# Two transformer layers with windowed attention, Fourier mixing and a gated feed-forward

A Trainium2 kernel in Tile, and a series of changes to it. Each change is traced through the code, then its result is given.

The kernel keeps the 1280-token state in `self.X` and runs two layers, each with input projection, attention, Fourier mixing, output projection and a gated feed-forward network. Precision is kept by splitting operands into a high and a low part, and the up-projection forms each 2 x 2 block product from seven products, with operands laid out by `prenorm` in `self.G`. Work is written as Python generators, and `mix` interleaves them at build time by always stepping the one with the lowest share done, returning when all have ended. Tiles come from tagged pools with few slots (`tmp` 5, `raw` 4, `w` 8), and the two large arenas `ar0` and `ar1` have one slot each. The framework adds the semaphores: an instruction waits for the earlier-traced accesses it conflicts with, except that two TensorE instructions get queue order only, and a slot is released after all accesses of its tile.

## The inputs

The reference program's inputs, by name, type and shape:

~~~text
x: float32 [1, 1024, 1024]
c: float32 [1, 1024]
ctx: float32 [1, 256, 1024]
c_ctx: float32 [1024]
w_ada: float32 [2, 1024, 6144]
b_ada: float32 [2, 6144]
norm_pre_mix: float32 [2, 1024]
norm_post_mix: float32 [2, 1024]
norm_pre_ffn: float32 [2, 1024]
norm_post_ffn: float32 [2, 1024]
w_in: float32 [2, 1024, 1280]
w_out: float32 [2, 1024, 1024]
w_fourier: float32 [2, 8, 64, 64]
sink: float32 [2, 8]
w_gate: float32 [2, 1024, 2816]
w_up: float32 [2, 1024, 2816]
w_down: float32 [2, 2816, 1024]
~~~

## The kernel

This version passes the check below. Parts that the changes do not touch are left out, as marked.

~~~python
from itertools import chain
import numpy as np
import concourse.bacc as bacc
import concourse.bass as bass
import concourse.tile as tile
from concourse import mybir
from concourse.bass_utils import run_bass_kernel_spmd
F32 = mybir.dt.float32
F32R = mybir.dt.float32r
BF16 = mybir.dt.bfloat16
F16 = mybir.dt.float16
I32 = mybir.dt.int32
AF = mybir.ActivationFunctionType
ALU = mybir.AluOpType
AX = mybir.AxisListType
L = 2
P = 128
D = 1024
KD = D // P
S = 1024
C = 256
T = C + S
BW = 640
HD = 64
NB = S // P
HID = 2816
KH_ = HID // P
NP = KH_ // 2
PAIRS = [(0, 4), (4, 8), (8, 11)]
HB = BW // 2
AHEAD = 4
KEPT = 8
EPS = 1e-6
NEG = -1e30
# ... lines 35 to 78 left out
def layout(inputs):
# ... lines 80 to 107 left out
    return o
def mix(*parts):
    live = [[g, 0, n] for g, n in parts]
    while live:
        p = min(live, key=lambda e: e[1] / e[2])
        c = next(p[0], StopIteration)
        if c is StopIteration:
            live.remove(p)
        else:
            p[1] += 1 if c is None else c
def run(*gens):
    for g in gens:
        for _ in g:
            pass
def steps(gen, n):
    for _ in range(n):
        next(gen, None)
def part(gen, n):
    for _ in range(n):
        if next(gen, StopIteration) is StopIteration:
            return
        yield
GRAIN = 0.6
ATT = (216, 184)
FILL = (160, 123)
def cost(m, k, w):
    return m * k * 3 * w / 2400
def units(gen, n):
    return part(gen, n), n
class Pair:
    def __init__(self, net, l, ctx, n, g, u, qs):
        self.net, self.nc, self.l, self.n, self.g, self.u, self.qs = net, net.nc, l, n, g, u, qs
        self.q0 = P * n if ctx else C + P * n
        self.k0, self.k1 = (0, 0) if ctx else (max(n - 1, 0), min(n + 2, NB))
        self.w = P * (self.k1 - self.k0)
        for blk in range(1 if ctx else (C + P * self.k1 - 1) // BW + 1):
            assert (l, blk, 0) in net.ready and (l, blk, 1) in net.ready
        self.kts = [2 + k for k in range(self.k0, self.k1)] + [0, 1]
        self.turns = (len(self.kts) + 1) // 2
        self.ng = net.sm.tile([P, 2], F32, tag="ng", name="ng")
        self.su = net.sm.tile([P, 2], F32, tag="su", name="su")
        self.pp, self.pt, self.pv = [], [], None
    def score(self, h):
        net, nc, w, g, n = self.net, self.nc, self.w, self.g, self.n
        s = net.sc.tile([P, 1024], F32, tag="sc", name="score")
# ... lines 153 to 173 left out
        if h == 1:
            self.out = net.qsp.tile([P, 2, P], F32, tag="pvl", name="pvl")
            nc.vector.reciprocal(self.out[:, 0].rearrange("p (h d) -> p h d", h=2), self.su[:].unsqueeze(2).broadcast_to([P, 2, HD]))
    def turn(self, j):
        net, nc = self.net, self.nc
        tp = net.ps.tile([P, 512], F32, tag="ps", name="tp")
# ... lines 180 to 189 left out
    def value(self, j):
        net, nc = self.net, self.nc
        if j == 0:
            self.pv = net.ps.tile([P, 384], F32, tag="ps", name="pv")
        n, ph, pl = self.pt[j]
        for i in range(n):
            k = 2 * j + i
            for e, pt in enumerate((ph, pl)):
                nc.tensor.matmul(self.pv[:, 0:256], net.V[:, self.kts[k], self.g, :], pt[:, 256 * i:256 * i + 256],
                                 start=(k == 0 and e == 0), stop=(k == len(self.kts) - 1 and e == 1))
    def finish(self):
        net, nc, pv = self.net, self.nc, self.pv
        m = 2 * self.g + self.u
        nc.tensor.transpose(pv[:, 256:384], self.out[:, 0], net.ident)
        t = self.out[:, 1]
        for o in range(2):
            a, b = slice(HD * o, HD * o + HD), slice(HD - HD * o, P - HD * o)
            c = slice(P * o, P * o + P)
            nc.scalar.copy(t[a, :], pv[b, c])
            nc.vector.tensor_tensor(t[a, :], pv[a, c], t[a, :], op=ALU.add)
        nc.vector.tensor_tensor(net.X[:, m, self.q0:self.q0 + P], t, pv[:, 256:384], op=ALU.mult)
        net.ready.add((self.l, self.q0 // P, m))
class Net:
    def __init__(self, tc, pools, io):
# ... lines 214 to 216 left out
        self.X = one.tile([P, KD, T], F32, name="X")
        self.arena = [None, None]
        self.new_arena(0)
        self.A = one.tile([P, 8 * BW + 4], F32, name="A")
        self.PTX = one.tile([P, 512], F32R, name="PTX")
# ... lines 222 to 231 left out
        self.cst = one.tile([P, NCONST - 2 * P], F32, name="cst")
        self.bf = one.tile([P, 3 * P], BF16, name="bf")
        self.half = one.tile([P, KD, 2, 2], F32, name="half")
        self.cT = one.tile([P, KD, 32], F32, name="cT")
        cin = one.tile([P, KD, 2], F32, name="cin")
        self.bada = one.tile([P, L, 48], F32, name="bada")
        self.gain = one.tile([P, L, 4, KD], F32, name="gain")
        self.bf1 = one.tile([P, P], BF16, name="bf1")
        self.sink = one.tile([P, L, 8], BF16, name="sink")
        self.mhalf = one.tile([P, 8], F32, name="mhalf")
        self.mod = [one.tile([P, 3, KD, 2, 2], F32, name=f"mod{l}") for l in range(L)]
        self.scl = [one.tile([P, 4, KD, 2], F32, name=f"scl{l}") for l in range(L)]
        self.fsc = [one.tile([P, 2, KD, 2], F32, name=f"fsc{l}") for l in range(L)]
        self.fpow = [one.tile([P, 2, 1], I32, name=f"fpow{l}") for l in range(L)]
        self.sp = [one.tile([P, 2, 2 * NP], I32, name=f"sp{l}") for l in range(L)]
        self.pe = one.tile([P, 2 * NP], I32, name="pe")
        self.ss = one.tile([P, 2, 2 * NP], F32, name="ss")
        self.dss = one.tile([P, KD * len(PAIRS)], F32, name="dss")
        self.dmax = one.tile([P, 1], F32, name="dmax")
        self.he = one.tile([P, 2, NP], I32, name="he")
        self.dn = [one.tile([P, NP], F32, name=f"dn{i}") for i in range(2)]
        self.dback = [one.tile([P, 2, 1], I32, name=f"dback{i}") for i in range(2)]
        self.inv = [one.tile([P, 2 * NP], F32, name=f"inv{l}") for l in range(L)]
# ... lines 255 to 262 left out
        sink = self.tmp.tile([P, L, 8], F32, tag="t", name="sink0")
        nc.sync.dma_start(sink[:], io["sink"])
        msk = self.tmp.tile([P, 2 * P], F32, tag="t", name="msk")
# ... lines 266 to 271 left out
        cv = self.tmp.tile([P, P], F32, tag="t", name="cv")[0:16, :]
        nc.sync.dma_start(cv, io["cvec"])
        nc.scalar.activation(cv, cv, AF.Silu)
        nc.sync.dma_start(self.cs[:].rearrange("h j (r n) -> (h j r) n", n=P), cv)
        nc.vector.tensor_copy(self.bf[:, 0:P], self.ident)
        nc.vector.memset(self.bf1[:], 1.0)
        nc.vector.memset(self.sink[:], 0.0)
        for i in range(3):
            row = slice(32 * i, 32 * i + 1)
            nc.vector.tensor_copy(self.sink[row], sink[row])
            if i < 2:
                nxt = slice(32 * i + 32, 32 * i + 33)
                part = self.tmp.tile([P, L, 8], BF16, tag="t", name="part")
                nc.vector.tensor_copy(part[nxt], sink[nxt])
                nc.vector.tensor_tensor(sink[nxt], sink[nxt], part[nxt], op=ALU.subtract)
                if i == 0:
                    nc.vector.tensor_copy(part[64:65], sink[64:65])
                    nc.vector.tensor_tensor(sink[64:65], sink[64:65], part[64:65], op=ALU.subtract)
        nc.vector.tensor_copy(self.bf[:, P:3 * P], msk[:])
    def turn_to(self, l):
        self.H, g = self.arena[l % 2], self.new_arena(1 - l % 2)
        self.KHI = [g[:, T * i:T * i + T] for i in range(2)]
        self.KLO = [g[:, 2 * T + T * i:2 * T + T * i + T] for i in range(2)]
        self.V = g[:, 4 * T:6 * T].rearrange("p (t g d) -> p t g d", g=2, d=P)
        self.PT = [g[:, 6 * T + 512 * i:6 * T + 512 * i + 512] for i in range(5)]
        self.PT.append(self.PTX[:])
    def new_arena(self, i):
        self.arena[i] = self.ar[i].tile([P, 16 * BW], F32R, tag="arena", name=f"arena{i}")
        return self.arena[i]
    def both(self, arena, c0=0, c1=BW):
        return lambda k: tuple(arena[:, BW * (2 * k + i) + c0:BW * (2 * k + i) + c1] for i in range(2))
    def segs(self, a, b):
        r = []
        if a < C:
            r.append((a, min(b, C), 1))
        if b > C:
            r.append((max(a, C), b, 0))
        return r
    def regions(self, w, narrow):
        if not narrow:
            yield 0, w, *self.psum(w)
            return
        h = w // 2 if w > 512 else w
        for a in range(0, w, h):
            t = self.ps.tile([P, 512], F32, tag="ps", name="accn")
            yield a, a + h, t[:, 0:h], [(t[:, 0:h], 0, h)]
    def psum(self, w):
        t = self.sc.tile([P, 1024], F32, tag="sc", name="acc")
        if w > 512:
            h = w // 2
            return t[:, 512 - h:512 + h], [(t[:, 512 - h:512], 0, h), (t[:, 512:512 + h], h, w)]
        return t[:, 0:w], [(t[:, 0:w], 0, w)]
    def weight(self, src, w=1024):
        nc = self.nc
        raw = self.raw.tile([P, 1024], F32, tag="raw", name="raw")
        nc.sync.dma_start(raw[:, 0:w], src)
        hi = self.w.tile([P, 1024], F32R, tag="w", name="hi")
        lo = self.w.tile([P, 1024], F32R, tag="w", name="lo")
        nc.scalar.copy(hi[:, 0:w], raw[:, 0:w])
        nc.vector.tensor_tensor(lo[:, 0:w], raw[:, 0:w], hi[:, 0:w].bitcast(F32), op=ALU.subtract)
        return hi, lo
    def power(self, out, bits, shift, top):
        nc, one, n = self.nc, float(1 << 23), bits.shape[1]
        e = self.pe[:, 0:n]
        nc.vector.tensor_scalar(e, bits, shift, None, op0=ALU.logical_shift_right)
        nc.vector.tensor_scalar(out[:, 0], e, -one, top * one, op0=ALU.mult, op1=ALU.add)
        nc.vector.tensor_scalar(out[:, 1], e, one, (254 - top) * one, op0=ALU.mult, op1=ALU.add)
    def scales(self, l, a, b):
        nc = self.nc
        ps = self.ps.tile([P, 2 * NP], F32, tag="ps", name="wsum")[:, 0:b - a]
        for j in range(2):
            nc.tensor.matmul(ps, self.ones, self.ss[:, j, a:b], start=(j == 0), stop=(j == 1))
        self.power(self.sp[l][:, :, a:b], ps.bitcast(I32), 24, 204)
    def load(self, l, i):
        raw = [self.raw.tile([P, 1024], F32, tag="raw", name="raw") for _ in range(2)]
        for j in range(2):
            self.nc.sync.dma_start(raw[j][:], self.io[("wgate", "wup")[i % 2]][l, i // 2 + NP * j])
        return raw
    def norms(self, l):
        n = 2 * AHEAD
        for i in range(2 * NP):
            raw = self.load(l, i)
            for j in range(2):
                self.nc.scalar.activation(raw[j][:], raw[j][:], AF.Square, accum_out=self.ss[:, j, i:i + 1])
            if i + 1 in (n, 2 * NP):
                self.scales(l, 0 if i < n else n, i + 1)
            yield 1
    WIDE = (1024, 512, 1024, 1024)
    def copy(self, l, i, j, n):
        return self.wc[l, i // 2, i % 2, j].rearrange("p (e n) -> p e n", e=2)[:, :, 0:n]
    def sums(self, l, i, raw, out, keep):
        nc = self.nc
        s = self.sp[l][:, 0, i:i + 1].bitcast(F32)
        def parts(j, src):
            hi, lo = out(j)
            nc.scalar.activation(hi, src, AF.Copy, scale=s)
            nc.vector.scalar_tensor_tensor(lo, src, s, hi, op0=ALU.mult, op1=ALU.subtract)
            if keep:
                to = self.copy(l, i, j, self.WIDE[j])
                nc.scalar.dma_start(to[:, 0], hi)
                nc.sync.dma_start(to[:, 1], lo)
        q = slice(0, 512), slice(512, 1024)
        a11, a12, a21, a22 = raw[0][:, q[0]], raw[0][:, q[1]], raw[1][:, q[0]], raw[1][:, q[1]]
        parts(0, raw[0][:])
        parts(1, a22)
        yield
        nc.vector.tensor_tensor(a22, a21, a22, op=ALU.add)
        nc.vector.tensor_tensor(a21, a11, a21, op=ALU.subtract)
        nc.vector.tensor_tensor(a11, a22, a11, op=ALU.subtract)
        nc.vector.tensor_tensor(a12, a12, a11, op=ALU.subtract)
        parts(2, raw[0][:])
        yield
        parts(3, raw[1][:])
        yield
    def ahead(self, l):
        def out(j):
            t = self.w.tile([P, 2, 1024], F16, tag="w", name="wa")
            return [t[:, e, 0:self.WIDE[j]] for e in range(2)]
        for i in range(2 * AHEAD):
            yield from self.sums(l, i, self.load(l, i), out, True)
    def wino(self, l, i):
        tiles = [self.w.tile([P, 2048], F16, tag="w", name="ww") for _ in range(4)]
        def out(j):
            return [tiles[j][:, 1024 * e:1024 * e + self.WIDE[j]] for e in range(2)]
        if i >= 2 * AHEAD:
            run(self.sums(l, i, self.load(l, i), out, False))
        else:
            for j in (0, 2, 3, 1):
                n = self.WIDE[j]
                self.nc.sync.dma_start(tiles[j][:].rearrange("p (e n) -> p e n", e=2)[:, :, 0:n], self.copy(l, i, j, n))
        return [(tiles[j], 512 * c) for j, c in ((0, 0), (0, 1), (3, 0), (1, 0), (3, 1), (2, 0), (2, 1))]
    def gemm(self, jobs, x, n):
        t = 0
        for k in range(n):
            xh, xl = x(k)
            ks = slice(P * k, P * k + P)
            for parts, (hi, lo) in jobs:
                for i, (wt, xt) in enumerate(((hi, xh), (lo, xh), (hi, xl))):
                    for ps, a, b in parts:
                        self.nc.tensor.matmul(ps, wt[:, ks], xt[:, a:b],
# ... lines 412 to 417 left out
    def ada(self, l, units, ahead, spare):
# ... lines 419 to 421 left out
        def load():
            if todo:
                u, q = todo.pop(0)
                if spare:
                    raw = spare.pop(0)
                else:
                    raw = self.raw.tile([P, 1024], F32, tag="raw", name="wada")[:].rearrange("p (k n) -> p k n", k=2)
                self.loaded = nc.sync.dma_start(raw, self.io["wada0"][u, q].rearrange("p (k n) -> p k n", k=2))
                raws.append(raw)
        def finish(u, t):
            p2 = self.ps.tile([P, 8], F32, tag="ps", name="ada2")
            for f in range(4):
                nc.tensor.matmul(p2[:, 2 * f:2 * f + 2], t[:, P * f:P * f + P],
                                 self.cst[:, SEL0:SEL0 + 2], start=True, stop=True)
            a, u4 = u // 4, u % 4
            ks = slice(2 * u4, 2 * u4 + 2)
            m = self.mod[l][:, a, ks]
            bias = self.bada[:, l, 4 * u:4 * u + 4].rearrange("p (k w) -> p k w", k=2)
            nc.vector.tensor_tensor(m, p2[:].rearrange("p (k w j) -> p k w j", k=2, w=2),
                                    bias.unsqueeze(3).broadcast_to([P, 2, 2, 2]), op=ALU.add)
            self.factors(l, a, ks)
        for n in ahead:
            for _ in range(n):
                load()
            yield 0
        for u in units:
            ps = self.ps.tile([P, 512], F32, tag="ps", name="ada")
# ... lines 449 to 457 left out
            t = self.tmp.tile([P, 512], F32, tag="t", name="adat")
            nc.scalar.copy(t[:], ps[:])
            yield 0
            finish(u, t)
            yield 0.5
    def nj(self, l, a):
        return 1 if l == L - 1 and a > 0 else 2
    def factors(self, l, a, ks):
        nj = self.nj(l, a)
        nc, s, m = self.nc, self.scl[l][:, :, :, 0:nj], self.mod[l][:, a, ks, :, 0:nj]
        def gains(n):
            return self.gain[:, l, n, ks].unsqueeze(2).broadcast_to([P, ks.stop - ks.start, nj])
        if a == 0:
            nc.vector.scalar_tensor_tensor(s[:, 0, ks], m[:, :, 1], 1.0, gains(0), op0=ALU.add, op1=ALU.mult)
        elif a == 1:
            nc.vector.tensor_tensor(s[:, 1, ks], m[:, :, 0], gains(1), op=ALU.mult)
        else:
            nc.vector.scalar_tensor_tensor(s[:, 2, ks], m[:, :, 0], 1.0, gains(2), op0=ALU.add, op1=ALU.mult)
            nc.vector.tensor_tensor(s[:, 3, ks], m[:, :, 1], gains(3), op=ALU.mult)
    def highest(self, col):
        nc = self.nc
        m = self.sm.tile([P, 1], F32, tag="mx", name="hx")
        ps = self.ps.tile([P, P], F32, tag="ps", name="fps")
        nc.tensor.matmul(ps[0:1, :], col, self.ident, start=True, stop=True)
        nc.vector.tensor_reduce(m[0:1, :], ps[0:1, :], axis=AX.X, op=ALU.max)
        ps = self.ps.tile([P, 8], F32, tag="ps", name="fps")
        nc.tensor.matmul(ps[:, 0:1], self.ones[0:1, :], m[0:1, :], start=True, stop=True)
        return ps[:, 0:1]
    def ffn_scale(self, l):
# ... lines 487 to 489 left out
        m = self.sm.tile([P, 4], F32, tag="fm", name="fm")
# ... lines 491 to 500 left out
    def modulation(self, l, parts):
        nc, part = self.nc, self.half
        for a in parts:
            nj = self.nj(l, a)
            for h in range(2):
                c = [self.qsp.tile([P, 512], F32, tag="qs", name="c") for _ in range(nj)]
                for j in range(nj):
                    nc.sync.dma_start(c[j][:], self.cs[h, j].unsqueeze(0).broadcast_to([P, 512]))
                for k in range(KD):
                    for w in range(2):
                        raw = self.tmp.tile([P, 512], F32, tag="t", name="wm")
                        nc.sync.dma_start(raw[:], self.io["wada"][l, a, h, k][:, 512 * w:512 * w + 512])
                        b = 16 * a + 2 * k + w
                        for j in range(nj):
                            t = raw if j == nj - 1 else self.tmp.tile([P, 512], F32, tag="t", name="junk")
# ... lines 516 to 522 left out
    def stats(self, src, w, key):
        nc = self.nc
        s = self.rp.tile([P, BW], F32, tag="r", name="ssq")
        for k in range(KD):
            if k == 0:
                nc.scalar.activation(s[:, 0:w], src(k), AF.Square)
            else:
                t = self.tmp.tile([P, BW], F32, tag="t", name="sq")
# ... lines 531 to 535 left out
        ps = self.ps.tile([P, 8], F32, tag="ps", name="nps")
        for t in range(n):
            nc.tensor.matmul(ps[:, t:t + 1], s[:, P * t:P * t + P], self.ones[:, 0:1], start=True, stop=True)
        m = self.sm.tile([P, 8], F32, tag="nm", name="nm")
        r = self.sm.tile([P, 8], F32, tag="nr", name="nr")
        e = self.sm.tile([P, 8], F32, tag="ne", name="ne")
# ... lines 542 to 551 left out
    def spread(self, key, w):
        nc = self.nc
        r = self.rs.pop(key)
        ps = self.sc.tile([P, 1024], F32, tag="sc", name="rps")
        for t in range(w // P):
            nc.tensor.transpose(ps[:, P * t:P * t + P], r[:, t:t + 1].broadcast_to([P, P]), self.ident)
        rr = self.rp.tile([P, BW], F32, tag="r", name="r")
        nc.scalar.copy(rr[:, 0:w], ps[:, 0:w])
        return rr
    def xstats(self, a, b, key):
        return self.stats(lambda k: self.X[:, k, a:b], b - a, key)
    def scaled(self, l, which, a, b, key):
        yield
        yield
        r = self.spread(key, b - a)
        yield
        for k in range(KD):
            self.scale(self.scl[l][:, 0], a, b, r, k, self.X[:, k, a:b])
            yield
    def scale(self, scl, a, b, r, k, out, src=None):
        src = self.X[:, k, a:b] if src is None else src
        for s0, s1, j in self.segs(a, b):
            c = slice(s0 - a, s1 - a)
            self.nc.vector.scalar_tensor_tensor(out[:, c], src[:, c], scl[:, k, j:j + 1], r[:, c],
                                                op0=ALU.mult, op1=ALU.mult)
    def shifted(self, l, a, b, k, t, arena):
        hh, hl = self.both(arena)(k)
        for s0, s1, j in self.segs(a, b):
            c = slice(s0 - a, s1 - a)
            sh = self.mod[l][:, 0, k, 0, j:j + 1]
            self.nc.scalar.activation(hh[:, c], t[:, c], AF.Identity, bias=sh)
            self.nc.vector.scalar_tensor_tensor(hl[:, c], t[:, c], sh, hh[:, c].bitcast(F32),
                                                op0=ALU.add, op1=ALU.subtract)
    def operands(self, l, a, b):
        for k in range(KD):
            self.shifted(l, a, b, k, self.X[:, k, a:b], self.arena[l % 2])
            yield 0.1
    def prenorm(self, l, a, b, key, G):
# ... lines 590 to 593 left out
        def parts(k, c, src):
            n = src.shape[1] // h
            src = src.rearrange("p (c n) -> p c n", c=n)
            hi, lo = (G[:, k, e, c:c + n, 0:h] for e in range(2))
            nc.scalar.copy(hi, src)
            nc.vector.tensor_tensor(lo, src, hi, op=ALU.subtract)
        for k in range(KD // 2):
            u = []
            for m in (k, k + KD // 2):
                t = self.tmp.tile([P, BW], F32, tag="t", name="hn")[:, 0:w]
# ... lines 604 to 619 left out
    def postnorm(self, l, which, a, b, done=None, share=False, y=None):
        nc = self.nc
        w = b - a
        src = self.io["xin"] if l == 0 and which == 0 else self.xs
        x = lambda k: self.X[:, k, a:b]
        y = y or x
        yield from self.stats(y, w, "post")
        r = self.spread("post", w)
        for k in range(KD):
            res = self.tmp.tile([P, BW], F32, tag="t", name="res")[:, 0:w]
            nc.sync.dma_start(res, src[:, k, a:b])
            self.scale(self.scl[l][:, 1 + 2 * which], a, b, r, k, x(k), y(k))
            eng = nc.gpsimd if share and k % 2 == 0 else nc.vector
            eng.tensor_tensor(x(k), res, x(k), op=ALU.add)
            if done:
                done(k, a, b)
            yield
    def inproj(self, l, blk, order, narrow=False):
        b0, b1 = BW * blk, BW * blk + BW
        for mt in order:
            a = C if (l == 1 and blk == 0 and mt >= 2) else b0
            w = b1 - a
            wt = self.weight(self.io["win"][l, mt])
            for r0, r1, ps, parts in self.regions(w, narrow and mt != 1):
                yield from self.gemm([(parts, wt)], self.both(self.H, a - b0 + r0), KD)
                self.evac(mt, ps, a + r0, a + r1)
            self.ready.add((l, blk, mt))
    def inproj0(self, tiles, weights, out):
        jobs = [([(ps, a + u, a + v) for a, _, _, parts in o for ps, u, v in parts], w) for o, w in zip(out, weights)]
        yield from self.gemm(jobs, self.both(self.H), KD)
        for mt, o in zip(tiles, out):
            for a, b, ps, _ in o:
                self.evac(mt, ps, a, b)
            self.ready.add((0, 0, mt))
    def evac(self, mt, ps, a, b):
        nc = self.nc
        w = b - a
        if mt == 0:
            kr = self.tmp.tile([P, BW], F32, tag="t", name="kr")
# ... lines 659 to 667 left out
        elif mt == 1:
            vt = self.tmp.tile([P, BW], F32, tag="t", name="vt")
            nc.scalar.copy(vt[:, 0:w], ps)
            for i0 in range(0, w // P, 4):
                n = min(4, w // P - i0)
                p2 = self.ps.tile([P, 512], F32, tag="ps", name="vps")
# ... lines 674 to 683 left out
    def rope(self, dst, ps, a, b):
        nc = self.nc
        for s0, s1, j in self.segs(a, b):
# ... lines 687 to 692 left out
            sw = self.tmp.tile([P, BW], F32, tag="t", name="sw")
# ... lines 694 to 697 left out
    def queries(self, l, ctx, n, g):
# ... lines 699 to 703 left out
        qs = self.qsp.tile([P, 4, P], F32R, tag="qs", name="qs")
# ... lines 705 to 710 left out
    def attn(self, l, blocks):
        units = [(c, n, g, u) for c, n in blocks for g in range(2) for u in range(2)]
        qs = {}
        def prepare(i):
            if i < len(units) and units[i][3] == 0:
                qs[units[i][:3]] = self.queries(l, *units[i][:3])
        prepare(0)
        before = None
        for i, un in enumerate(units + [None]):
# ... lines 720 to 739 left out
            before = now
    def split(self, hi, lo, src):
        self.nc.scalar.copy(hi, src)
        self.nc.vector.tensor_tensor(lo, src, hi.bitcast(F32), op=ALU.subtract)
    def fourier(self, l):
# ... lines 745 to 748 left out
        wf = self.tmp.tile([P, 512], F32, tag="t", name="wf")
        nc.sync.dma_start(wf[:], self.io["wfour"][l].rearrange("p q d -> p (q d)"))
        wcol = self.sm.tile([P, 4, 2], F32, tag="wcol", name="wcol")
        ucol = self.sm.tile([P, 4, 2], F32, tag="ucol", name="ucol")
        def fold(p):
# ... lines 754 to 764 left out
            jk = self.tmp.tile([P, 256], F32, tag="t", name="junk")
# ... lines 766 to 770 left out
        for i, c0 in ((0, CC0), (1, SS0)):
            ps = self.ps.tile([P, 512], F32, tag="ps", name="abps")
# ... lines 773 to 775 left out
        for p in range(4):
# ... lines 777 to 779 left out
            for e, src in enumerate(parts):
                ps = self.ps.tile([P, 512], F32, tag="ps", name="v12")
# ... lines 782 to 786 left out
        wp = self.ps.tile([P, 8], F32, tag="ps", name="wps")
# ... lines 788 to 790 left out
        for odd in range(2):
            th, tl = self.weight(self.io["tabs"][odd])
            for p in range(4):
                ps = self.ps.tile([P, 512], F32, tag="ps", name="pq")
# ... lines 795 to 806 left out
                if not odd:
                    t = self.tmp.tile([P, 256], F32, tag="t", name="pw")
                    nc.vector.scalar_tensor_tensor(t[:], self.ALT, wcol[:, p, 0:1], cs, op0=ALU.mult, op1=ALU.add)
                    cs = t
                else:
                    t = self.tmp.tile([P, 256], F32, tag="t", name="pw")
# ... lines 813 to 826 left out
        def first(p):
            ps = self.ps.tile([P, 512], F32, tag="ps", name="vc")
            for j in range(2):
                nc.tensor.matmul(ps[:, 256 * j:256 * j + 256], X[:, 4 + p, P * j:P * j + P], self.AB[:, p, :],
                                 start=True, stop=True)
            self.split(*H(2 * p), ps[:])
        first(0)
        yield 0.9
        for p in range(4):
# ... lines 836 to 839 left out
            po = self.ps.tile([P, C], F32, tag="ps", name="fc")
# ... lines 841 to 863 left out
    def keep(self, f, blocks):
        a, b = blocks[f // 4]
        return [self.X[:, 2 * (f % 4) + e, a:b].bitcast(F16) for e in range(2)]
    def ffn_up(self, l, blocks, seq):
        nc, h = self.nc, (blocks[0][1] - blocks[0][0]) // 2
        both = {}
        def matrix(blk, f, kind):
            i, G = 2 * f + kind, self.G[blk]
            if f < AHEAD or (f, kind) not in both:
                both[f, kind] = self.wino(l, i)
            ops = both[f, kind]
            inv = self.inv[l][:, i:i + 1]
            j = f % 2 if f < AHEAD else blk
            g, to = self.GT[j], self.GT[2 * kind + j]
            one = self.ps.tile([P, 512], F32, tag="ps", name="p1")[:, 0:h]
            rest = self.sc.tile([P, 1024], F32, tag="sc", name="p2")
            two, three = rest[:, 0:h], rest[:, 512:512 + h]
            def product(ps, a, c, start):
                w, o = ops[a]
                for k in range(KD // 2):
                    for t, (e, x) in enumerate(((0, 0), (1, 0), (0, 1))):
                        at = 1024 * e + o + P * k
                        nc.tensor.matmul(ps, w[:, at:at + P], G[:, k, x, c, 0:h], start=(start and k + t == 0),
                                         stop=(k == KD // 2 - 1 and t == 2), skip_group_check=True)
            C21, C22, C11, C12 = (to[:, q, 0:h] for q in range(4))
            product(one, 0, 0, True)
            nc.scalar.copy(C11, one)
            yield
            product(three, 1, 1, True)
            nc.vector.tensor_tensor(C11, C11, three, op=ALU.add)
            yield
            product(one, 5, 6, False)
            nc.scalar.copy(C12, one)
            yield
            product(two, 4, 3, True)
            yield
            product(one, 2, 4, False)
            nc.scalar.copy(C22, one)
            nc.vector.tensor_tensor(C22, C22, two, op=ALU.add)
            yield
            product(two, 6, 2, False)
            nc.vector.tensor_tensor(C12, C12, two, op=ALU.add)
            if kind == 0:
                nc.scalar.activation(to[:, 1:4, 0:h], to[:, 1:4, 0:h], AF.Silu, scale=inv)
            else:
                nc.vector.scalar_tensor_tensor(to[:, 1:4, 0:h], to[:, 1:4, 0:h], inv, g[:, 1:4, 0:h],
                                               op0=ALU.mult, op1=ALU.mult)
            yield
            product(one, 3, 5, False)
            if kind == 0:
                nc.scalar.activation(C21, one, AF.Silu, scale=inv)
                yield
                return
            nc.vector.scalar_tensor_tensor(C21, one, inv, g[:, 0, 0:h], op0=ALU.mult, op1=ALU.mult)
            src = to[:, :, 0:h]
            mx = self.sm.tile([P, 1], F32, tag="mx", name="hm")
            sp = self.sm.tile([P, 1], I32, tag="sp", name="hp")
# ... lines 921 to 927 left out
            if kept:
                hi, lo = self.keep(f, blocks)
            else:
                hi, lo = (self.tmp.tile([P, 4 * HB], F16, tag="t", name="hid")[:, 0:4 * h] for _ in range(2))
            hv, lv = (v.rearrange("p (q n) -> p q n", q=4) for v in (hi, lo))
            nc.scalar.activation(hv, src, AF.Copy, scale=s)
            nc.vector.scalar_tensor_tensor(lv, src, s, hv, op0=ALU.mult, op1=ALU.subtract)
            if not kept:
                for part, v in enumerate((hi, lo)):
                    nc.sync.dma_start(self.hs[blk, f, part, :, 0:4 * h], v)
            yield
        c = 12 * h / 2400
        before = None
        for m in seq + [None]:
            now = matrix(*m) if m else iter(())
            for who in (now, now, before, now, before, now, now):
                if who is not None and next(who, 0) is None:
                    yield c
            before = now
    def down_norms(self, l):
        ss = self.dss
        n = 0
        for m in range(KD):
            for p0, p1 in PAIRS:
                raw = self.raw.tile([P, 1024], F32, tag="raw", name="raw")[:, 0:2 * P * (p1 - p0)]
                self.nc.sync.dma_start(raw, self.io["wdown"][l, m, :, 2 * P * p0:2 * P * p1])
                self.nc.scalar.activation(raw, raw, AF.Square, accum_out=ss[:, n:n + 1])
                n += 1
                yield 1
        self.nc.vector.tensor_reduce(self.dmax[:], ss[:], axis=AX.X, op=ALU.max)
    def down_scale(self, blk):
        nc, r = self.nc, self.dn[blk]
        one = float(1 << 23)
        nc.vector.tensor_scalar(r[:].bitcast(I32), self.he[:, blk], one, -14 * one, op0=ALU.mult, op1=ALU.add)
        m = self.sm.tile([P, 2], F32, tag="fm", name="dm")
        nc.vector.tensor_reduce(m[:, 0:1], r[:], axis=AX.X, op=ALU.max)
        nc.vector.scalar_tensor_tensor(m[:, 1:2], m[:, 0:1], m[:, 0:1], self.dmax[:], op0=ALU.mult, op1=ALU.mult)
        nc.vector.tensor_scalar(m[:, 1:2], m[:, 1:2], 1e-30, None, op0=ALU.max)
        self.power(self.dback[blk], self.highest(m[:, 1:2]).bitcast(I32), 24, 204)
        nc.vector.tensor_scalar(r[:], r[:], self.dback[blk][:, 0].bitcast(F32), None, op0=ALU.mult)
    def hidden(self, l, blocks):
        w2 = 2 * (blocks[0][1] - blocks[0][0])
        near, far = (self.ar[i].tile([P, 8, 2, 2 * BW], F16, tag="arena", name="hid") for i in (1 - l % 2, l % 2))
        n = NP - KEPT
        places = [[self.keep(f, blocks) for f in range(KEPT)] + [[near[:, i, e, 0:w2] for e in range(2)] for i in range(n)],
                  [[near[:, n + i, e, 0:w2] for e in range(2)] for i in range(n)]
                  + [[far[:, i, e, 0:w2] for e in range(2)] for i in range(KEPT)]]
        for blk in range(2):
            for f in range(KEPT if blk == 0 else 0, NP):
                for e in range(2):
                    self.nc.sync.dma_start(places[blk][f][e], self.hs[blk, f, e, :, 0:w2])
        return places
    def ffn_down(self, l, blk, places, c0, c1, dst):
        nc, w = self.nc, c1 - c0
        back = self.dback[blk][:, 1].bitcast(F32)
        t = 0
        for m in range(KD):
            ps, parts = self.psum(w)
            for p0, p1 in PAIRS:
                n = 2 * P * (p1 - p0)
                raw = self.raw.tile([P, 1024], F32, tag="raw", name="raw")
                nc.sync.dma_start(raw[:, 0:n], self.io["wdown"][l, m, :, 2 * P * p0:2 * P * p1])
                wt = self.w.tile([P, 2, 1024], F16, tag="w", name="wd")
                for f in range(p0, p1):
                    c = slice(2 * P * (f - p0), 2 * P * (f - p0) + 2 * P)
                    r = self.dn[blk][:, f:f + 1]
                    nc.scalar.activation(wt[:, 0, c], raw[:, c], AF.Copy, scale=r)
                    nc.vector.scalar_tensor_tensor(wt[:, 1, c], raw[:, c], r, wt[:, 0, c], op0=ALU.mult, op1=ALU.subtract)
                for f in range(p0, p1):
                    xs = [v.rearrange("p (s n) -> p s n", s=2)[:, :, c0:c1] for v in places[blk][f]]
                    for s in range(2):
                        k = slice(2 * P * (f - p0) + P * s, 2 * P * (f - p0) + P * s + P)
                        for i, (e, x) in enumerate(((0, 0), (1, 0), (0, 1))):
                            for out, u, v in parts:
                                nc.tensor.matmul(out, wt[:, e, k], xs[x][:, s, u:v], start=(f + s + i == 0),
                                                 stop=(f == NP - 1 and s == 1 and i == 2))
                                t += (v - u) / 2400
                    if t > GRAIN:
                        yield t
                        t = 0
            nc.scalar.activation(dst(m), ps, AF.Copy, scale=back)
            yield t
            t = 0
    def rope_tables(self):
        self.nc.sync.dma_start(self.COS, self.io["rope"][:, 0])
        self.nc.sync.dma_start(self.SIN, self.io["rope"][:, 1])
    def program(self):
        nc = self.nc
        A, B = (0, BW), (BW, T)
        for k in range(KD):
            nc.sync.dma_start(self.X[:, k, 0:BW], self.io["xin"][:, k, 0:BW])
        spare = [self.X[:, 2 * i:2 * i + 2, BW:BW + 512] for i in range(4)]
        spare += [self.A[:, 1024 * i:1024 * i + 1024].rearrange("p (k n) -> p k n", k=2) for i in range(5)]
# ... lines 1021 to 1024 left out
        run(self.xstats(*A, "A"))
        pre = self.scaled(0, 0, *A, "A")
        ops = self.operands(0, *A)
        next(early), steps(pre, 3)
        out = [list(self.regions(BW, i == 2)) for i in range(3)]
        for u in range(4):
            steps(early, 6)
            steps(pre, 2)
            steps(ops, 2)
        with self.tc.issue_after(self.loaded.ins):
            self.rope_tables()
            for k in range(KD):
                nc.sync.dma_start(self.X[:, k, BW:T], self.io["xin"][:, k, BW:T])
        work = self.ada(0, range(4, 12), (1,), [])
        next(work)
        first, side = iter(()), self.xstats(*B, "B")
        for l in range(L):
            last = l == L - 1
            self.turn_to(l)
            if l == 0:
                steps(side, 4)
                run(self.inproj0(tiles, weights, out))
            else:
                mix((self.inproj(l, 0, (6, 7, 8)), cost(3, KD, BW - C)), (first, 12))
                self.rope_tables()
            side = chain(side, self.scaled(l, 0, *B, "B"))
            if l == 0:
                mix((self.inproj(l, 0, (3, 4, 5)), cost(3, KD, BW)), (side, 10), (part(work, 2), 1))
            else:
                mix((self.inproj(l, 0, (1, 0, 2, 3, 4, 5)), cost(6, KD, BW - C)), (side, 14))
            blocks = [A, B] if l == 0 else [(C, C + 512), (C + 512, T)]
            w = blocks[0][1] - blocks[0][0]
# ... lines 1057 to 1059 left out
            fill = chain(self.inproj(l, 0, (6, 7, 8, 9) if l == 0 else (9,)), self.operands(l, *B),
                         self.inproj(l, 1, range(10), True), self.fourier(l), self.outproj(l, *blocks[0], True))
            early = chain(self.norms(l), self.ahead(l)) if l == 0 else iter(())
            mix((fill, FILL[l]), (self.attn(l, queries), ATT[l]), (work, 17), (early, 2 * NP + 6 * AHEAD))
            def operands(i):
                return self.ar[i].tile([P, 4 * 2 * 7 * HB], F16, tag="arena", name="ffn")[:].rearrange(
                    "p (k e c n) -> p k e c n", k=4, e=2, c=7)
            def spill(k, a, b):
                nc.sync.dma_start(self.xs[:, k, a:b], self.X[:, k, a:b])
            def done(k, a, b, last=last):
                if last:
                    nc.sync.dma_start(self.io["out"][:, k, a - C:b - C], self.X[:, k, a:b])
                else:
                    nc.sync.dma_start(self.xs[:, k, a:b], self.X[:, k, a:b])
            self.G = [operands(1 - l % 2), None]
            self.ffn_scale(l)
            side = chain(self.postnorm(l, 0, *blocks[0], spill, share=True), self.xstats(*blocks[0], "A"),
                         self.prenorm(l, *blocks[0], "A", self.G[0]))
            mix((self.outproj(l, *blocks[1]), cost(KD, KD, w)), (side, 27))
            self.G[1] = operands(l % 2)
            side = chain(self.postnorm(l, 0, *blocks[1], spill), self.xstats(*blocks[1], "B"),
                         self.prenorm(l, *blocks[1], "B", self.G[1]))
            mod = lambda *parts: iter(()) if last else self.modulation(l + 1, parts)
            one = 84 * w / 4800
            seq = [(blk, f, kind) for blk in range(2) for f in range(AHEAD) for kind in range(2)]
            seq += [(blk, f, kind) for f in range(AHEAD, NP - 1) for kind in range(2) for blk in range(2)]
            seq += [(blk, NP - 1, kind) for blk in range(2) for kind in range(2)]
            up = self.ffn_up(l, blocks, seq)
            mix((part(up, 14 * AHEAD - 2), 2 * AHEAD * one), (side, 27))
            mix((part(up, 14 * AHEAD - 7), 2 * AHEAD * one), (self.down_norms(l), 24))
            mix((up, one * (44 - 4 * AHEAD)), (mod(0, 1), 64), (iter(()) if last else self.norms(l + 1), 2 * NP))
            self.down_scale(0)
            places = self.hidden(l, blocks)
            down = lambda blk, c0, c1, dst: (self.ffn_down(l, blk, places, c0, c1, dst), cost(KD, KH_, c1 - c0))
            first = lambda m: self.Y[:, m, 0:w]
            (a0, b0), (a1, b1) = blocks
            norm = self.postnorm(l, 1, a0, b0, done, y=first)
            if not last:
                pre, side = self.ahead(l + 1), mod(2)
                mix(down(0, 0, w, first), (part(pre, 4 * AHEAD), 4 * AHEAD), (side, 32))
                self.down_scale(1)
                side = chain(norm, self.xstats(*A, "A"), self.scaled(l + 1, 0, *A, "A"))
                mix(down(1, 0, w, lambda m: self.X[:, m, a1:b1]), (side, 30), (pre, 8 * AHEAD))
                self.new_arena((l + 1) % 2)
                run(self.operands(l + 1, *A))
                first, side = self.postnorm(l, 1, a1, b1, done, share=True), self.xstats(*B, "B")
            else:
                mix(down(0, 0, w, first))
                self.down_scale(1)
                h = w // 2
                m = a1 + h
                mix(down(1, 0, h, lambda k: self.X[:, k, a1:m]), (norm, 13))
                mix(down(1, h, w, lambda k: self.X[:, k, m:b1]), (self.postnorm(l, 1, a1, m, done), 14))
                run(self.postnorm(l, 1, m, b1, done, share=True))
INS = ["xin", "cin", "cvec", "wada0", "wada", "bada", "gain", "win", "wout", "wgate", "wup", "wdown", "wfour", "sink",
       "const", "rope", "tabs", "alt"]
def kernel(**inputs):
# ... lines 1117 to 1119 left out
    io = {n: nc.dram_tensor("in_" + n, a.shape, mybir.dt.from_np(a.dtype), kind="ExternalInput").ap()
          for n, a in arrays.items()}
    io["out"] = nc.dram_tensor("out", (P, KD, S), F32, kind="ExternalOutput").ap()
# ... lines 1123 to 1126 left out
    out = np.asarray(r.results[0]["out"])
    return np.ascontiguousarray(out.transpose(2, 1, 0).reshape(1, S, D))
def build(tc, io):
    psum = bass.MemoryType.PSUM
    with (tc.tile_pool(name="one", bufs=1) as one, tc.tile_pool(name="raw", bufs=4) as raw,
          tc.tile_pool(name="w", bufs=8) as w, tc.tile_pool(name="ar0", bufs=1) as ar0,
          tc.tile_pool(name="ar1", bufs=1) as ar1, tc.tile_pool(name="tmp", bufs=5) as tmp, tc.tile_pool(name="rp", bufs=2) as rp,
          tc.tile_pool(name="qsp", bufs=2) as qsp, tc.tile_pool(name="sm", bufs=4) as sm,
          tc.tile_pool(name="sc", bufs=2, space=psum) as sc, tc.tile_pool(name="ps", bufs=4, space=psum) as ps):
        net = Net(tc, (one, raw, w, tmp, rp, qsp, sm, sc, ps, ar0, ar1), io)
        net.program()
~~~

## The check

Each version is built for the chip and then run in the instruction-level simulator with its race detector on. The run must end, and the outputs must be finite and agree with the reference within bounds. A version can fail by a data race (a PSUM bank conflict among them), a semaphore race, a deadlock, NaN or inf, wrong values, a read of memory that it has not written, or a refusal by the build. The simulator fills memory that was never written with NaN and refuses most reads of bytes that still belong to an earlier tile. Tile gives a tile its slot at its first write; tiles of one tag take their slots in the order in which the code first writes them, while other ready work may be reordered; a deadlock over slots is found when the kernel is built.

## Change 1, to the kernel above

~~~diff
--- before.py
+++ after.py
@@ -366,10 +366,10 @@
             hi, lo = out(j)
             nc.scalar.activation(hi, src, AF.Copy, scale=s)
             nc.vector.scalar_tensor_tensor(lo, src, s, hi, op0=ALU.mult, op1=ALU.subtract)
+            n = self.WIDE[j]
             if keep:
-                to = self.copy(l, i, j, self.WIDE[j])
-                nc.scalar.dma_start(to[:, 0], hi)
-                nc.sync.dma_start(to[:, 1], lo)
+                for e, part in enumerate((hi, lo)):
+                    nc.sync.dma_start(self.copy(l, i, j, n)[:, e], part)
         q = slice(0, 512), slice(512, 1024)
         a11, a12, a21, a22 = raw[0][:, q[0]], raw[0][:, q[1]], raw[1][:, q[0]], raw[1][:, q[1]]
         parts(0, raw[0][:])
@@ -385,8 +385,7 @@
         yield
     def ahead(self, l):
         def out(j):
-            t = self.w.tile([P, 2, 1024], F16, tag="w", name="wa")
-            return [t[:, e, 0:self.WIDE[j]] for e in range(2)]
+            return [self.tmp.tile([P, 1024], F16, tag="t", name="wa")[:, 0:self.WIDE[j]] for _ in range(2)]
         for i in range(2 * AHEAD):
             yield from self.sums(l, i, self.load(l, i), out, True)
     def wino(self, l, i):
@@ -1085,9 +1084,8 @@
             seq += [(blk, f, kind) for f in range(AHEAD, NP - 1) for kind in range(2) for blk in range(2)]
             seq += [(blk, NP - 1, kind) for blk in range(2) for kind in range(2)]
             up = self.ffn_up(l, blocks, seq)
-            mix((part(up, 14 * AHEAD - 2), 2 * AHEAD * one), (side, 27))
-            mix((part(up, 14 * AHEAD - 7), 2 * AHEAD * one), (self.down_norms(l), 24))
-            mix((up, one * (44 - 4 * AHEAD)), (mod(0, 1), 64), (iter(()) if last else self.norms(l + 1), 2 * NP))
+            mix((part(up, 56 * AHEAD // 4), 14 * AHEAD * one / 7), (side, 27))
+            mix((up, one * (44 - 2 * AHEAD)), (self.down_norms(l), 24), (mod(0), 32))
             self.down_scale(0)
             places = self.hidden(l, blocks)
             down = lambda blk, c0, c1, dst: (self.ffn_down(l, blk, places, c0, c1, dst), cost(KD, KH_, c1 - c0))
@@ -1095,11 +1093,10 @@
             (a0, b0), (a1, b1) = blocks
             norm = self.postnorm(l, 1, a0, b0, done, y=first)
             if not last:
-                pre, side = self.ahead(l + 1), mod(2)
-                mix(down(0, 0, w, first), (part(pre, 4 * AHEAD), 4 * AHEAD), (side, 32))
+                mix(down(0, 0, w, first), (self.norms(l + 1), 2 * NP), (mod(1), 32))
                 self.down_scale(1)
                 side = chain(norm, self.xstats(*A, "A"), self.scaled(l + 1, 0, *A, "A"))
-                mix(down(1, 0, w, lambda m: self.X[:, m, a1:b1]), (side, 30), (pre, 8 * AHEAD))
+                mix(down(1, 0, w, lambda m: self.X[:, m, a1:b1]), (side, 30), (self.ahead(l + 1), 6 * AHEAD), (mod(2), 32))
                 self.new_arena((l + 1) % 2)
                 run(self.operands(l + 1, *A))
                 first, side = self.postnorm(l, 1, a1, b1, done, share=True), self.xstats(*B, "B")
~~~

The change gives `ahead` two `tmp` tiles per product, stores both on `nc.sync`, regroups the `norms`, `down_norms` and `modulation` work, and lets the first `mix` take 56 steps of `up`. Two things are to be checked: whether every `up` step that reads `self.G[1]` is issued after `prenorm` has written it, and whether the five slots of tag `"t"` serve `ahead` beside its neighbours without a deadlock.

`matrix` yields seven times, and the tuple `(now, now, before, now, before, now, now)` gives the first matrix 5 steps and each later round 7, so the eight block 0 matrices that head `seq` fill 5 + 49 = 54 steps. Steps 55 and 56 are `product(one, 0, 0, True)` and `product(three, 1, 1, True)` of `(1, 0, 0)`. They read `self.G[1]` for all four `k`.

`mix` orders them against `side` by share alone. `part` yields `None`, which counts 1, against a weight of `14 * AHEAD * one / 7`, 89.6 in layer 0. With `up` at 54/89.6 it takes step 55 once `side` has counted about 17 of its 27. `postnorm` alone is entered with 12, 13 and 14, and `xstats` follows it, so `prenorm`, last in `side`, is unfinished there. The reads are traced ahead of its last writes and get no wait on them. In layer 0 those bytes of `ar[0]` still belong to the arena tile used as `self.H`.

A pair of `wa` tiles is written, read and stored inside one `parts` call without a `yield`, so the slots of tag `"t"` hold. The reads of `self.G[1]` break.

Verdict: it reads memory that it has not written, or goes out of bounds.

Result: the version read memory that it had not written, or went out of bounds.

~~~text
RuntimeError: Attempt to read data for sbuf tensor ffn_6071 (id: 582) accessed memory that's potentially conflicting with
  - arena0_89 (line 299, 
~~~

## Change 2, to the kernel above

~~~diff
--- before.py
+++ after.py
@@ -366,10 +366,10 @@
             hi, lo = out(j)
             nc.scalar.activation(hi, src, AF.Copy, scale=s)
             nc.vector.scalar_tensor_tensor(lo, src, s, hi, op0=ALU.mult, op1=ALU.subtract)
+            n = self.WIDE[j]
             if keep:
-                to = self.copy(l, i, j, self.WIDE[j])
-                nc.scalar.dma_start(to[:, 0], hi)
-                nc.sync.dma_start(to[:, 1], lo)
+                for e, part in enumerate((hi, lo)):
+                    nc.sync.dma_start(self.copy(l, i, j, n)[:, e], part)
         q = slice(0, 512), slice(512, 1024)
         a11, a12, a21, a22 = raw[0][:, q[0]], raw[0][:, q[1]], raw[1][:, q[0]], raw[1][:, q[1]]
         parts(0, raw[0][:])
@@ -385,8 +385,7 @@
         yield
     def ahead(self, l):
         def out(j):
-            t = self.w.tile([P, 2, 1024], F16, tag="w", name="wa")
-            return [t[:, e, 0:self.WIDE[j]] for e in range(2)]
+            return [self.tmp.tile([P, 1024], F16, tag="t", name="wa")[:, 0:self.WIDE[j]] for _ in range(2)]
         for i in range(2 * AHEAD):
             yield from self.sums(l, i, self.load(l, i), out, True)
     def wino(self, l, i):
@@ -1086,8 +1085,7 @@
             seq += [(blk, NP - 1, kind) for blk in range(2) for kind in range(2)]
             up = self.ffn_up(l, blocks, seq)
             mix((part(up, 14 * AHEAD - 2), 2 * AHEAD * one), (side, 27))
-            mix((part(up, 14 * AHEAD - 7), 2 * AHEAD * one), (self.down_norms(l), 24))
-            mix((up, one * (44 - 4 * AHEAD)), (mod(0, 1), 64), (iter(()) if last else self.norms(l + 1), 2 * NP))
+            mix((up, one * (44 - 2 * AHEAD)), (self.down_norms(l), 24), (mod(0), 32))
             self.down_scale(0)
             places = self.hidden(l, blocks)
             down = lambda blk, c0, c1, dst: (self.ffn_down(l, blk, places, c0, c1, dst), cost(KD, KH_, c1 - c0))
@@ -1095,11 +1093,10 @@
             (a0, b0), (a1, b1) = blocks
             norm = self.postnorm(l, 1, a0, b0, done, y=first)
             if not last:
-                pre, side = self.ahead(l + 1), mod(2)
-                mix(down(0, 0, w, first), (part(pre, 4 * AHEAD), 4 * AHEAD), (side, 32))
+                mix(down(0, 0, w, first), (self.norms(l + 1), 2 * NP), (mod(1), 32))
                 self.down_scale(1)
                 side = chain(norm, self.xstats(*A, "A"), self.scaled(l + 1, 0, *A, "A"))
-                mix(down(1, 0, w, lambda m: self.X[:, m, a1:b1]), (side, 30), (pre, 8 * AHEAD))
+                mix(down(1, 0, w, lambda m: self.X[:, m, a1:b1]), (side, 30), (self.ahead(l + 1), 6 * AHEAD), (mod(2), 32))
                 self.new_arena((l + 1) % 2)
                 run(self.operands(l + 1, *A))
                 first, side = self.postnorm(l, 1, a1, b1, done, share=True), self.xstats(*B, "B")
~~~

The change gives `ahead` two `tmp` tiles per product, stores both on `nc.sync`, and moves `norms(l + 1)`, `ahead(l + 1)` and parts of `modulation` into later mixes. Two things are to be checked: whether the five slots of tag `"t"` serve `ahead` beside its neighbours without a deadlock, and whether `sp` and `scl` of layer `l + 1` are written before their first readers.

In `parts` the two `wa` tiles are written by `nc.scalar.activation` and `nc.vector.scalar_tensor_tensor` and read by that subtraction and two `nc.sync.dma_start`, all in one call with no `yield`. They need only the `raw` pair that `load` has filled and `self.sp`. Beside layer 0's `ahead`, `adat` keeps one slot over a `yield 0`, and even with `wf` and a `pw` of `fourier` live two remain. Beside layer 1's, `res` in `postnorm` is taken and last read between two yields, and `mod(2)`, for which `nj` is 1, takes a single `wm` at a time. Each pair finds its two slots of five and frees them without any later tile of tag `"t"`.

`norms(l + 1)` writes `sp` beside `down(0, 0, w, first)`. `mix` returns only when every generator has ended, and `ahead(l + 1)` starts in the next one. `mod(0)` fills `s[:, 0]` beside `up`, ahead of `scaled(l + 1, 0, *A, "A")`. `mod(1)` and `mod(2)` fill indices 1 to 3, which are used inside layer `l + 1`, after both mixes. Each reader follows its writer in the code and waits for it.

Verdict: it passes the check.

Result: the version passed the check.

## Change 3, to the kernel above

~~~diff
--- before.py
+++ after.py
@@ -1095,11 +1095,10 @@
             (a0, b0), (a1, b1) = blocks
             norm = self.postnorm(l, 1, a0, b0, done, y=first)
             if not last:
-                pre, side = self.ahead(l + 1), mod(2)
-                mix(down(0, 0, w, first), (part(pre, 4 * AHEAD), 4 * AHEAD), (side, 32))
+                mix(down(0, 0, w, first), (self.norms(l + 1), 2 * NP), (mod(1), 32))
                 self.down_scale(1)
                 side = chain(norm, self.xstats(*A, "A"), self.scaled(l + 1, 0, *A, "A"))
-                mix(down(1, 0, w, lambda m: self.X[:, m, a1:b1]), (side, 30), (pre, 8 * AHEAD))
+                mix(down(1, 0, w, lambda m: self.X[:, m, a1:b1]), (side, 30), (self.ahead(l + 1), 6 * AHEAD), (mod(2), 32))
                 self.new_arena((l + 1) % 2)
                 run(self.operands(l + 1, *A))
                 first, side = self.postnorm(l, 1, a1, b1, done, share=True), self.xstats(*B, "B")
~~~

The change runs `norms(l + 1)` and `mod(1)` beside the first `ffn_down`, leaving their earlier calls in place, and puts `ahead(l + 1)` and `mod(2)` beside the second. Two things are to be checked: whether a second pass of `norms` and `mod(1)` leaves the right values in `sp` and `scl`, and whether `ahead` and `ffn_down` share the slots of `raw` and `w` without a deadlock.

The second `norms(l + 1)` squares the same `wgate` and `wup` into the columns of `self.ss`, which already hold the sums of `norms(0)` before the first pass and so are overwritten, and `scales` derives `sp[l + 1]` from them. Nothing reads `sp[l + 1]` between the passes: `up` uses `sp[l]`, and `ahead(l + 1)` starts only in the following `mix`. The second `mod(1)` is the only user of `self.half` at that time. `mod(0, 1)` already runs two parts through that tile in turn, so a part does not depend on its old contents. `factors` forms `s[:, 1, ks]` from `m` and `gains(1)`, not from `s`, so the same factors are stored again, ahead of layer `l + 1`.

`ahead` holds its `raw` pair over two yields, up to `parts(3, raw[1][:])`. Two of four slots remain for `ffn_down`, which takes one `raw` per entry of `PAIRS` and last reads it before `if t > GRAIN`. `wt` is read by its matmuls on both sides of that line's yields, and a `wa` tile is stored in the `parts` call that writes it. Only `wt` keeps a `w` slot over a yield, one of eight, so no `wa` tile waits on later code.

Verdict: it passes the check.

Result: the version passed the check.

## Change 4, to the kernel above

~~~diff
--- before.py
+++ after.py
@@ -385,8 +385,7 @@
         yield
     def ahead(self, l):
         def out(j):
-            t = self.w.tile([P, 2, 1024], F16, tag="w", name="wa")
-            return [t[:, e, 0:self.WIDE[j]] for e in range(2)]
+            return [self.tmp.tile([P, 1024], F16, tag="t", name="wa")[:, 0:self.WIDE[j]] for _ in range(2)]
         for i in range(2 * AHEAD):
             yield from self.sums(l, i, self.load(l, i), out, True)
     def wino(self, l, i):
~~~

The change makes `ahead` take two separate F16 tiles from `tmp` for each product instead of one two-part tile from `w`. Two things are to be checked: whether the five slots of tag `"t"` serve `ahead` and the generators mixed with it without a deadlock, and whether each `wa` tile keeps its slot until its `dma_start` into `self.copy` has read it.

Each `parts` call takes two `wa` tiles of 1024 F16 values, 2048 bytes, which fit a slot of `BW` F32 values, 2560 bytes. Both are written, subtracted and stored before the next `yield`, from a `raw` pair already loaded. In layer 0 `adat` keeps one slot over `yield 0`, and even with `wf` and a `pw` of `fourier` live two remain. For layer 1 `part(pre, 4 * AHEAD)` stops after 16 yields, five whole rounds of `sums` and one yield, and at that point only a `raw` pair is held. `res` in `postnorm` is used up between two yields, and `mod(2)`, for which `nj` is 1, takes a single `wm` at a time. No `wa` tile waits for a later tile of tag `"t"`, so no circle forms.

`hi` is read by `scalar_tensor_tensor` and `nc.scalar.dma_start(to[:, 0], hi)`, and `lo` by `nc.sync.dma_start(to[:, 1], lo)`. `out` returns slices only, but a release depends on recorded accesses, the stores included. The next tile's first write therefore waits for the store's full count of 16, which the Trainium skill, "DMA: Bandwidth & Descriptors", gives as the sign that all data has landed.

Verdict: it passes the check.

Result: the version passed the check.

## Change 5, on top of change 2

~~~diff
--- before.py
+++ after.py
@@ -953,6 +953,7 @@
                 self.nc.scalar.activation(raw, raw, AF.Square, accum_out=ss[:, n:n + 1])
                 n += 1
                 yield 1
+        self.dmax = self.sm.tile([P, 1], F32, tag="dmax", name="dmax")
         self.nc.vector.tensor_reduce(self.dmax[:], ss[:], axis=AX.X, op=ALU.max)
     def down_scale(self, blk):
         nc, r = self.nc, self.dn[blk]
@@ -1084,7 +1085,7 @@
             seq += [(blk, f, kind) for f in range(AHEAD, NP - 1) for kind in range(2) for blk in range(2)]
             seq += [(blk, NP - 1, kind) for blk in range(2) for kind in range(2)]
             up = self.ffn_up(l, blocks, seq)
-            mix((part(up, 14 * AHEAD - 2), 2 * AHEAD * one), (side, 27))
+            mix((part(up, 56 * AHEAD // 4), 14 * AHEAD * one / 7), (side, 27))
             mix((up, one * (44 - 2 * AHEAD)), (self.down_norms(l), 24), (mod(0), 32))
             self.down_scale(0)
             places = self.hidden(l, blocks)
~~~

The change allocates `self.dmax` from `sm` at the end of `down_norms` and lets the first `mix` take 56 steps of `up` instead of 54. Two things are to be checked: whether every `up` step that reads `self.G[1]` is issued after `prenorm` has written it, and whether the new `dmax` tile is written before, and held through, both calls of `down_scale`.

Block 0 heads `seq` with 2 * AHEAD = 8 matrices of seven pieces. The tuple steps `now` five times and `before` twice, so a matrix's last two pieces fall into the next round, and the first 54 steps all belong to block 0. `56 * AHEAD // 4` is 56. The two further steps open `(1, 0, 0)` and read columns 0 and 1 of `self.G[1]` for `k` 0 to 3.

Their writer `prenorm` closes the chain `side` in the same `mix`, which compares `e[1] / e[2]` and waits for no generator to end. `part` yields `None`, which counts 1, so `up` stands at 54/89.6 and 55/89.6 in layer 0 and is taken as soon as `side` has counted about 17 of its 27, and `prenorm` has writes left there. A read traced ahead of a write gets no wait on it, so it meets bytes of `ar[0]` that still belong to layer 0's arena tile, `self.H`.

`dmax` takes one of four slots per layer. `tensor_reduce` writes it before its `mix` returns, ahead of `down_scale(0)` and `down_scale(1)`, and only the two layers' tiles share its tag. That place holds.

Verdict: it reads memory that it has not written, or goes out of bounds.

Result: the version read memory that it had not written, or went out of bounds.

~~~text
RuntimeError: Attempt to read data for sbuf tensor ffn_6071 (id: 581) accessed memory that's potentially conflicting with
  - arena0_89 (line 299, 
~~~

## Change 6, on top of change 2

~~~diff
--- before.py
+++ after.py
@@ -366,10 +366,10 @@
             hi, lo = out(j)
             nc.scalar.activation(hi, src, AF.Copy, scale=s)
             nc.vector.scalar_tensor_tensor(lo, src, s, hi, op0=ALU.mult, op1=ALU.subtract)
-            n = self.WIDE[j]
             if keep:
-                for e, part in enumerate((hi, lo)):
-                    nc.sync.dma_start(self.copy(l, i, j, n)[:, e], part)
+                to = self.copy(l, i, j, self.WIDE[j])
+                nc.scalar.dma_start(to[:, 0], hi)
+                nc.sync.dma_start(to[:, 1], lo)
         q = slice(0, 512), slice(512, 1024)
         a11, a12, a21, a22 = raw[0][:, q[0]], raw[0][:, q[1]], raw[1][:, q[0]], raw[1][:, q[1]]
         parts(0, raw[0][:])
~~~

The change issues the store of `hi` in `sums` from `nc.scalar` and that of `lo` from `nc.sync`, where both were issued from `nc.sync`. Two things are to be checked: whether the loads in `wino` wait for the stores of both halves of `self.copy`, and whether each `wa` tile in `tmp` keeps its slot until the store on its own queue has read it.

For `i` below 2 * AHEAD, `wino` loads `self.copy(l, i, j, n)` with both values of `e` in one `dma_start`, so its source overlaps `to[:, 0]` and `to[:, 1]`. Layer 0's stores are traced in the `mix` that holds `early`, and layer 1's in the one with `down(1, 0, w, ...)`. Both mixes end before that layer's `ffn_up`. The load thus follows two recorded writes and waits for each. The Trainium skill, "DMA: Bandwidth & Descriptors", states that a shared queue does not order two DMAs and that the full completion count does. Placing the stores on two queues therefore removes no order that the load relied on.

`hi` and `lo` are separate `wa` tiles. `hi` is accessed by the activation, by `scalar_tensor_tensor` and by the store on `nc.scalar`, and `lo` by `scalar_tensor_tensor` and the store on `nc.sync`. A slot's release depends on every access of its tile, whichever queue issued it. The store of `hi` needs only the activation traced before it, so neither queue waits on later work and both slots come free.

Verdict: it passes the check.

Result: the version passed the check.
